# A change to a kernel

A Trainium2 kernel in raw Bass. Each change is traced through the code before it is run; then its result is given, and at the end why.

## The inputs

From the reference program:

~~~python
D_MODEL = 2048
BATCH = 1
SEQ = 256
DEPTH = 1
CHUNK = 64
SSM_EXPAND = 2
D_INNER = SSM_EXPAND * D_MODEL
SSM_HEAD_DIM = 64
SSM_HEADS = D_INNER // SSM_HEAD_DIM
SSM_GROUPS = 8
SSM_STATE = 128
CONV_K = 4
CONV_DIM = D_INNER + 2 * SSM_GROUPS * SSM_STATE
ATT_HEAD_DIM = 64
ATT_HEADS = D_MODEL // ATT_HEAD_DIM
ATT_KV_HEADS = 8
WINDOW = 128
WINDOW_CHUNKS = WINDOW // CHUNK
REL_BUCKETS = 32
REL_MAX_DIST = 128
D_FF = 4 * D_MODEL
EPS = 1e-6
Z_OFF = 0
XBC_OFF = Z_OFF + D_INNER
DT_OFF = XBC_OFF + CONV_DIM
Q_OFF = DT_OFF + SSM_HEADS
K_OFF = Q_OFF + ATT_HEADS * ATT_HEAD_DIM
V_OFF = K_OFF + ATT_KV_HEADS * ATT_HEAD_DIM
GA_OFF = V_OFF + ATT_KV_HEADS * ATT_HEAD_DIM
GB_OFF = GA_OFF + D_MODEL
IN_COLS = GB_OFF + D_MODEL
kernel_name = 'hybrid_ssd_swa_sink_encoder'
_drawn_inputs = setup_inputs
def setup_inputs(seed: int = 0) -> dict:
    key = jax.random.key(seed)
    ks = jax.random.split(key, 20)
    f32 = jnp.float32
    def nrm(k, shape, fan_in):
        return jax.random.normal(k, shape, f32) * (fan_in ** -0.5)
    x = jax.random.normal(ks[0], (BATCH, SEQ, D_MODEL), f32)
    rel_table = jax.random.normal(ks[1], (REL_BUCKETS, ATT_HEADS), f32) * 0.5
    norm1_w = 1.0 + 0.05 * jax.random.normal(ks[2], (DEPTH, D_MODEL), f32)
    w_in = nrm(ks[3], (DEPTH, D_MODEL, IN_COLS), D_MODEL)
    conv_w = nrm(ks[4], (DEPTH, CONV_K, CONV_DIM), CONV_K)
    conv_b = 0.02 * jax.random.normal(ks[5], (DEPTH, CONV_DIM), f32)
    dt0 = jnp.exp(jax.random.uniform(ks[6], (DEPTH, SSM_HEADS), f32,
                                     math.log(1e-3), math.log(1e-1)))
    dt_bias = dt0 + jnp.log(-jnp.expm1(-dt0))
    a_log = jnp.log(jax.random.uniform(ks[7], (DEPTH, SSM_HEADS), f32, 1.0, 16.0))
    d_skip = 1.0 + 0.05 * jax.random.normal(ks[8], (DEPTH, SSM_HEADS), f32)
    ssm_norm_w = 1.0 + 0.05 * jax.random.normal(ks[9], (DEPTH, D_INNER), f32)
    sinks = 0.5 * jax.random.normal(ks[10], (DEPTH, ATT_HEADS), f32)
    w_proj_ssm = nrm(ks[11], (DEPTH, D_INNER, D_MODEL), D_INNER)
    w_proj_attn = nrm(ks[12], (DEPTH, ATT_HEADS * ATT_HEAD_DIM, D_MODEL), ATT_HEADS * ATT_HEAD_DIM)
    w_out = nrm(ks[13], (DEPTH, D_MODEL, D_MODEL), D_MODEL)
    norm2_w = 1.0 + 0.05 * jax.random.normal(ks[14], (DEPTH, D_MODEL), f32)
    w_up = nrm(ks[15], (DEPTH, D_MODEL, D_FF), D_MODEL)
    w_down = nrm(ks[16], (DEPTH, D_FF, D_MODEL), D_FF)
    final_norm_w = 1.0 + 0.05 * jax.random.normal(ks[17], (D_MODEL,), f32)
    return {'x': x, 'rel_table': rel_table, 'norm1_w': norm1_w, 'w_in': w_in,
            'conv_w': conv_w, 'conv_b': conv_b, 'dt_bias': dt_bias, 'a_log': a_log,
            'd_skip': d_skip, 'ssm_norm_w': ssm_norm_w, 'sinks': sinks,
            'w_proj_ssm': w_proj_ssm, 'w_proj_attn': w_proj_attn, 'w_out': w_out,
            'norm2_w': norm2_w, 'w_up': w_up, 'w_down': w_down,
            'final_norm_w': final_norm_w}
def setup_inputs(seed=0):
    import zlib
    import numpy as np
    out = dict(_drawn_inputs(seed))
    spreads = {}
    factors = {'conv_b': 4.045, 'd_skip': 9.565, 'sinks': 8.0}
    for name, (base, spread) in spreads.items():
        noise = np.random.default_rng([zlib.crc32(name.encode()), seed]).standard_normal(out[name].shape)
        drawn = base * np.exp(spread * noise) if base else spread * noise
        out[name] = jnp.asarray(drawn.astype(out[name].dtype))
    for name, factor in factors.items():
        out[name] = (out[name] * factor).astype(out[name].dtype)
    return out
~~~

## The kernel

This version passes the check below. Parts that the changes do not touch are left out, as marked.

~~~python
from contextlib import ExitStack
import numpy as np
import concourse.bass as bass
from concourse import mybir
F32 = mybir.dt.float32
F32R = mybir.dt.float32r
ALU = mybir.AluOpType
ACT = mybir.ActivationFunctionType
AX = mybir.AxisListType
P = 128
T = 256
TB = T // P
D = 2048
DI = 4096
L = 64
NCH = T // L
SSM_H, SSM_G, NST = 64, 8, 128
HPG = SSM_H // SSM_G
ATT_H, KV, HD = 32, 8, 64
WIN = 2 * L
BUCKETS, MAX_DIST = 32, 128
DFF = 8192
EPS = 1e-6
# ... lines 24 to 32 left out
IN_COLS = GB_OFF + D
CW = 512
KT = D // P
KPU = 2
# ... lines 37 to 42 stand in the diff
C_CONVB = C_CONVW + 4 * CONV_T
C_N1 = C_CONVB + CONV_T
C_N2 = C_N1 + KT
C_SSMN = C_N2 + KT
# ... lines 47 to 53 left out
SW = 3 * P
K_ONES = K_MASK + SW
K_ALL = K_ONES + P
LINE = 192
# ... lines 58 to 62 left out
    def along(self, coef, reg):
        return Lin(self.c, self.terms + ((coef, reg),))
# ... lines 65 to 72 left out
    def val(self):
        v = self.c
        for k, r in self.terms:
            v = r * k + v
        return v
def at(base, step, i):
    return Lin(base + step * i) if isinstance(i, int) else Lin(base).along(step, i)
def cut_at_off(i, size, off):
    return slice(off + i * size, off + (i + 1) * size) if isinstance(i, int) else bass.ds(i * size + off, size)
def cut_at(i, size):
    return slice(i * size, (i + 1) * size) if isinstance(i, int) else bass.ds(i * size, size)
class Chunk:
    def __init__(self, unit, units, number):
        self.unit = unit
        self.units = units
        self.end = unit + units
        self.bank = number.mod(2)
        self.turn = number.over(2)
        self.left = self.turn + 1
DT_UNITS = 2
# ... lines 93 to 98 left out
U_OUT = U_MERGE + 4 * MERGE_U - 2 * UPC
U_MLP = U_OUT + 4 * UPC
HALF_U = 8 * UPC + 4 * 2 * UPC
N_BC, N_Q, N_X, N_MERGE, N_OUT, N_MLP, HALF_N = 2, 6, 10, 28, 42, 46, 12
# ... lines 103 to 113 left out
def gb_chunk(j):
    return Chunk(at(U_MERGE - UPC, MERGE_U, j), UPC, at(N_MERGE - 1, 4, j))
def ssm_chunk(j):
    return Chunk(at(U_MERGE, MERGE_U, j), 2 * UPC, at(N_MERGE, 4, j))
def att_chunk(j):
    return Chunk(at(U_MERGE + 2 * UPC, MERGE_U, j), UPC, at(N_MERGE + 1, 4, j))
# ... lines 120 to 127 left out
def joined(a, b):
    return {u: a.get(u, []) + b.get(u, []) for u in sorted({*a, *b})}
def next_ga(j):
    return Chunk(at(U_MERGE + 3 * UPC, MERGE_U, j), UPC, at(N_MERGE + 2, 4, j))
def next_gb(j):
    return Chunk(at(U_MERGE + 4 * UPC, MERGE_U, j), UPC, at(N_MERGE + 3, 4, j))
# ... lines 134 to 146 stand in the diff
    ctx = ExitStack()
    with ctx:
        def sb(name, shape, dt=F32, stack=ctx):
            return stack.enter_context(nc.sbuf_tensor(name, shape, dt))
        def sem(name):
            return ctx.enter_context(nc.semaphore(name))
# ... lines 153 to 166 stand in the diff
        kdup = sb("kdup", [P, KV, L + T], stack=mix)
        v_win = sb("v_win", [P, NCH, CW], stack=mix)
        bias_g = sb("bias_g", [P, 4, WIN], stack=mix)
# ... lines 170 to 181 left out
        cb_g = sb("cb_g", [P, SW], stack=mix)
        smx = sb("smx", [P, 5, 8], stack=mix)
        mix.close()
# ... lines 185 to 190 stand in the diff
        zs = xc
        sq = xdt[:, :, :].rearrange("p b (j t) -> p (b j) t", t=T)
        ms_g, rstd_g = sq[:, 2, :], sq[:, 3, :]
        mrg = ExitStack()
        y_lo = sb("y_lo", [P, 32, T], F32R, stack=mrg)
        att_lo = sb("att_lo", [P, KT, T], F32R, stack=mrg)
        sga = sb("sga", [P, TB, CW], stack=mrg)
        sgb = sb("sgb", [P, TB, CW], stack=mrg)
        y_hi = sb("y_hi", [P, 32, T], F32R, stack=mrg)
# ... lines 200 to 211 stand in the diff
        acc = [ctx.enter_context(nc.psum_tensor(f"acc{n}", [P, 2, 512], F32)) for n in range(2)]
        mp = ctx.enter_context(nc.psum_tensor("mp", [P, 4, 512], F32))
# ... lines 214 to 223 stand in the diff
        line_done, line_copied, skew_stored = sem("line_done"), sem("line_copied"), sem("skew_stored")
        pads_ready, kv_copied, kv_spread = sem("pads_ready"), sem("kv_copied"), sem("kv_spread")
        q_copied = sem("q_copied")
        xraw_ready, conv_step, conv_done, silu_done = sem("xraw_ready"), sem("conv_step"), sem("conv_done"), sem("silu_done")
# ... lines 228 to 234 left out
        gate_step, gated, squared, sumsq_done = sem("gate_step"), sem("gated"), sem("squared"), sem("sumsq_done")
        cb_step, fold_step, folded = sem("cb_step"), sem("fold_step"), sem("folded")
        gn_step, ms_ready, gn_ln, rstd0_ready, y_out = sem("gn_step"), sem("ms_ready"), sem("gn_ln"), sem("rstd0_ready"), sem("y_out")
        y_hi_done, y_lo_done, att_lo_done = sem("y_hi_done"), sem("y_lo_done"), sem("att_lo_done")
# ... lines 239 to 254 stand in the diff
                    sp.wait_ge(lo_ready, (n + (1 - RING)).val())
                sp.dma_start(raw[:, slot, :].rearrange("p (k c) -> p k c", k=src.shape[1]), src).then_inc(loaded[slot], 16)
            def chunk(ch, w, col, row0=0):
                for u in range(ch.units):
                    r = row0 + u * KPU * P
                    rows = w[r:r + KPU * P] if isinstance(r, int) else w[bass.ds(r, KPU * P)]
                    src = rows[:, col:col + CW] if isinstance(col, int) else rows[:, bass.ds(col, CW)]
# ... lines 262 to 286 left out
            with sp.Fori(0, 2) as half:
                with sp.Fori(0, 4) as pair:
                    for j in range(2):
# ... lines 290 to 299 stand in the diff
            pool.memset(v_win[0:L, 0, :], 0.0).then_inc(pads_ready, 1)
            pool.memset(xraw[:, :, 0:3], 0.0).then_inc(pads_ready, 1)
            def group_qkv(g):
                pool.tensor_copy(q_g[:, :, :], qatt[:, cut_at(g, 2), :]).then_inc(qkv_ready, 1)
# ... lines 304 to 323 left out
                group_qkv(g + 1)
            group(SSM_G - 1)
            for p in range(4):
# ... lines 327 to 332 stand in the diff
                for u in range(count):
                    for hook in (hooks or {}).get(u, ()):
                        hook()
                    m = n + u
                    slot = m.mod(RING)
                    act.wait_ge(loaded[slot], (m.over(RING) + 1).times(16).val())
                    if m.c >= RING:
                        act.wait_ge(unit_used, (m + (1 - RING)).val())
                    act.activation(w_hi[:, slot, :], raw[:, slot, :], ACT.Copy).then_inc(hi_ready, 1)
            def wait_full(ch):
# ... lines 343 to 374 stand in the diff
                act.wait_ge(line_copied, 1)
                src = bass.AP(line_sb.tensor, line_sb.offset, [list(line_sb.ap[0]), [0, L], [1, LINE]])
                act.dma_start(bias_skew, src).then_inc(skew_stored, 16)
            def dt_bias():
                act.wait_ge(unit_used, DT_UNITS)
                act.activation(dtw[:, 0, :], mp[0:SSM_H, 0, 0:T], ACT.Identity,
                               bias=cols[0:SSM_H, C_DTB:C_DTB + 1]).then_inc(dt_act, 1)
                act.activation(smx[0:SSM_H, 0, 0:1], cols[0:SSM_H, C_ALOG:C_ALOG + 1], ACT.Exp).then_inc(dt_act, 1)
            def dt_exp():
                act.wait_ge(dt_step, 2)
                act.activation(dtw[:, 2, :], dtw[:, 1, :], ACT.Exp).then_inc(dt_act, 1)
            def dt_ln():
# ... lines 387 to 393 left out
            def load_decays(g):
                for n in range(2):
                    for half in range(2):
                        first = g * HPG + 4 * n
                        src = decay_rows[half, first:first + 4] if isinstance(first, int) else decay_rows[half, bass.ds(first, 4)]
                        src = bass.AP(src.tensor, src.offset, [[0, L], [SW, 4], [1, SW]])
# ... lines 400 to 502 left out
            def gate(ch, dst):
                wait_full(ch)
                act.activation(dst, acc[ch.bank][:, :, :], ACT.Sigmoid).then_inc(chunk_free[ch.bank], 1)
            def cut_y(part):
# ... lines 507 to 513 left out
                else:
                    dst, src = att_hi[:, cut_at(part - 8, 4), :], qatt[:, cut_at(part - 8, 4), :]
# ... lines 516 to 522 left out
            def merge_gates(j, last):
                cut_chunk(ssm_chunk(j), {3: [lambda: gate(gb_chunk(j), sgb[:, :, :])]})
                cut_chunk(att_chunk(j))
                if not last:
                    cut_chunk(next_ga(j))
                    def gate_a():
                        act.wait_ge(chunk_free[0], ssm_chunk(j).left.val())
                        gate(next_ga(j), sga[:, :, :])
                    def sgb_used():
                        act.wait_ge(mg_done, at(2, 2, j).val())
# ... lines 533 to 554 stand in the diff
                    tiles = bass.ds(pair * 8 + 4 * j, 4)
                def relu_():
                    wait_full(ch)
                    act.activation(relu[:, :, :], banks(ch), ACT.Relu).then_inc(chunk_free[ch.bank], 1)
                    act.wait_ge(chunk_free[ch.bank], ch.left.val())
                def square_():
                    act.activation(relu2[:, :, :], relu[:, :, :], ACT.Square).then_inc(relu_sq, 1)
                    act.wait_ge(relu_sq, (q + 1).val())
                def hi_():
                    act.activation(hT_hi[:, tiles, :], relu2[:, :, :], ACT.Copy).then_inc(hT_hi_done, 1)
# ... lines 565 to 581 stand in the diff
                for u in range(count):
                    for hook in (hooks or {}).get(u, ()):
                        hook()
                    m = n + u
                    slot = m.mod(RING)
                    dve.wait_ge(hi_ready, (m + 1).val())
                    dve.tensor_tensor(w_lo[:, slot, :], raw[:, slot, :], w_hi[:, slot, :], ALU.subtract).then_inc(lo_ready, 1)
            def wait_full(ch):
# ... lines 590 to 624 stand in the diff
            def dt_a():
                dve.wait_ge(dt_act, 2)
                v = dtw[:, 0, :]
# ... lines 628 to 765 left out
                def gate():
                    dve.wait_ge(chunk_free[1], z.left.val())
                    dve.wait_ge(gate_step, at(4, 4, g).val())
                    dve.tensor_tensor(yg, yg, zs[:, :, :], ALU.mult).then_inc(gated, 1)
# ... lines 770 to 807 left out
            def merge(j, last):
                ssm, att = ssm_chunk(j), att_chunk(j)
                def mcols(b):
                    return merged[:, b, cut_at(j, CW)]
                def ssm_part():
# ... lines 813 to 816 left out
                def att_part():
                    wait_full(att)
                    dve.wait_ge(chunk_free[1], att.turn.val())
                    for b in range(TB):
                        dve.tensor_tensor(sgb[:, b, :], acc[1][:, b, :], sgb[:, b, :], ALU.mult).then_inc(mg_step if b == 0 else chunk_free[1], 1)
                    dve.wait_ge(chunk_free[0], ssm.left.val())
# ... lines 823 to 855 stand in the diff
                    tiles = bass.ds(pair * 8 + 4 * j, 4)
                def run():
# ... lines 858 to 878 stand in the diff
                if ch.turn.c > 0:
                    pe.wait_ge(chunk_free[ch.bank], ch.turn.val())
            def token_major(ch, hi, lo, hooks=None):
                nk = ch.units * KPU
                start_chunk(ch)
                for u in range(ch.units):
# ... lines 885 to 887 left out
                    slot = m.mod(RING)
                    pe.wait_ge(lo_ready, (m + 1).val())
                    for kk in range(KPU):
                        k = u * KPU + kk
                        wh, wl = (w[:, slot, kk * CW:(kk + 1) * CW] for w in (w_hi, w_lo))
                        for b in range(TB):
                            bs = slice(b * P, (b + 1) * P)
                            o = acc[ch.bank][:, b, :]
                            pe.matmul(o, hi[:, k, bs], wh, start=(k == 0), stop=False)
# ... lines 897 to 903 stand in the diff
                        hook()
                    m = ch.unit + u
                    slot = m.mod(RING)
                    pe.wait_ge(lo_ready, (m + 1).val())
                    for kk in range(KPU):
                        k = u * KPU + kk
# ... lines 910 to 933 stand in the diff
                    ws = slice(kk * P, (kk + 1) * P)
                    o = mp[:, 0, 0:T]
                    pe.matmul(o, w_hi[:, u, ws], st_hi[:, k, :], start=(k == 0), stop=False)
                    pe.matmul(o, w_hi[:, u, ws], st_lo[:, k, :], start=False, stop=False)
                    mm = pe.matmul(o, w_lo[:, u, ws], st_hi[:, k, :], start=False, stop=(k == KT - 1))
                mm.then_inc(unit_used, 1)
            pe.wait_ge(table_loaded, 32)
            pe.matmul(mp[0:ATT_H, 3, 0:LINE], relt_sb, onehot_sb, start=True, stop=True).then_inc(line_done, 1)
            feature_major(K_CHUNK)
            def dt_transposes():
                pe.wait_ge(dt_ready, 1)
                for n, tile in enumerate((8, 9)):
                    for blk in range(TB):
                        mm = pe.transpose(mp[:, 2, (2 * n + blk) * SSM_H:(2 * n + blk + 1) * SSM_H],
                                          dtw[:, tile, blk * P:(blk + 1) * P], ident[0:SSM_H, 0:SSM_H])
                mm.then_inc(dtT_done, 1)
            token_major(V_CHUNK, st_hi, st_lo)
            feature_major(bc_chunk(0), {3: [dt_transposes]})
            for j in range(1, 4):
                feature_major(bc_chunk(j))
            feature_major(q_chunk(0))
            def cb_products(groups):
                def run():
                    pe.wait_ge(silu_done, 4)
                    pe.wait_ge(tmcols_ready, 1)
                    pe.wait_ge(line_copied, 1)
                    for g in groups:
                        if g >= 4:
                            pe.wait_ge(cbm_ready, g - 3)
                        b_, c_ = bc[:, g, :], bc[:, SSM_G + g, :]
                        pe.matmul(mp[:, g % 4, 0:T], b_[:, 0:P], c_, start=True, stop=True)
                        pe.matmul(mp[:, g % 4, T:SW], b_[:, P:T], c_[:, P:T], start=True, stop=True).then_inc(cb_done, 1)
# ... lines 966 to 971 left out
            def group(g):
# ... lines 973 to 1009 left out
                def weighted_values():
                    pe.wait_ge(pT_copied, (it + 1).val())
                    for c in range(NCH):
                        for e in range(2):
                            o = mp[e * HD:(e + 1) * HD, 0, :].rearrange("p (t q) -> p t q", t=2)[:, :, c * L:(c + 1) * L]
                            pt = probsT[:, e, :].rearrange("p (b t q) -> p b t q", b=2, t=2)[:, c // 2, :, (c % 2) * L:(c % 2 + 1) * L]
                            mm = pe.matmul(o, v_g[:, c, :], pt, start=True, stop=True)
# ... lines 1017 to 1025 left out
            feature_major(z_chunk(0), part(group(0), 0))
            with pe.Fori(0, SSM_G - 1) as g:
                feature_major(next_x(g), part(group(g), UPC))
                feature_major(next_z(g), joined(part(group(g), 2 * UPC), part(group(g + 1), 0)))
# ... lines 1030 to 1036 stand in the diff
                    token_major(next_ga(j), st_hi, st_lo)
                    token_major(next_gb(j), st_hi, st_lo)
# ... lines 1039 to 1057 stand in the diff
    nb = BUCKETS // 2
    ret = (rel > 0).astype(np.int32) * nb
    n = np.abs(rel)
# ... lines 1061 to 1064 left out
def kernel(x, rel_table, norm1_w, w_in, conv_w, conv_b, dt_bias, a_log, d_skip, ssm_norm_w, sinks,
# ... lines 1066 to 1075 left out
    cols = np.concatenate([
# ... lines 1077 to 1081 left out
    consts = np.concatenate([np.eye(P, dtype=np.float32), tri, one, tri, one], axis=1)
# ... lines 1083 to 1101 left out
~~~

## The check

Each version is built for the chip and then run in the instruction-level simulator with its race detector on. The run must end, and the outputs must be finite and agree with the reference within bounds. A version can fail by a data race, a semaphore race, a deadlock, NaN or inf, wrong values, a read of memory that it has not written, or a refusal by the build. The simulator fills memory that was never written with NaN and refuses most reads of bytes that still belong to an earlier tile.

## Change 1, to the kernel above

~~~diff
--- before.py
+++ after.py
@@ -37,6 +37,7 @@
 UPC = KT // KPU
 RING = 4
 UE = KPU * CW
+MAIN, LAST = (slice(0, 3 * CW // 2), slice(3 * CW // 2, 3 * CW)), slice(3 * CW, D)
 MASKED = -1.0e30
 CONV_T = CONV_DIM // P
 C_CONVW = 0
@@ -134,13 +135,13 @@
 def out_chunk(j):
     return Chunk(Lin(U_OUT + j * UPC), UPC, Lin(N_OUT + j))
 def up_chunk(half, j, pair=None):
-    unit = Lin(U_MLP + j * UPC).along(HALF_U, half)
-    number = Lin(N_MLP + j).along(HALF_N, half)
+    unit = at(U_MLP + j * UPC, HALF_U, half)
+    number = at(N_MLP + j, HALF_N, half)
     if pair is not None:
         unit, number = unit.along(2 * UPC, pair), number.along(2, pair)
     return Chunk(unit, UPC, number)
 def down_chunk(half, j):
-    return Chunk(Lin(U_MLP + (8 + 2 * j) * UPC).along(HALF_U, half), 2 * UPC, Lin(N_MLP + 8 + j).along(HALF_N, half))
+    return Chunk(at(U_MLP + (8 + 2 * j) * UPC, HALF_U, half), 2 * UPC, at(N_MLP + 8 + j, HALF_N, half))
 def build(nc, x, w_in, w_ssm, w_att, w_out, w_up, w_down, rel_table, fnorm, cols_in, consts_in, onehot_in, out):
     decay_rows = nc.dram_tensor("decay_rows", (2, SSM_H, SW), F32).ap()
     bias_skew = nc.dram_tensor("bias_skew", (ATT_H, L, LINE), F32).ap()
@@ -153,14 +154,17 @@
         raw = sb("raw", [P, RING, UE])
         w_hi = sb("w_hi", [P, RING, UE], F32R)
         w_lo = sb("w_lo", [P, RING, UE], F32R)
-        st_hi = sb("st_hi", [P, KT, T], F32R)
-        st_lo = sb("st_lo", [P, KT, T], F32R)
         cols = sb("cols", [P, C_ALL])
         consts = sb("consts", [P, K_ALL])
-        stat = sb("stat", [P, 16])
+        stat = sb("stat", [P, 24])
+        sums = stat[:, 0:8].rearrange("p (b n) -> p b n", b=TB)
+        ms, root, rstd_1, newton, rstd, rstd_sq = (stat[:, n:n + TB] for n in range(8, 20, 2))
         ident = consts[:, K_ID:K_ID + P]
         mask = consts[:, K_MASK:K_MASK + SW]
         ones = consts[:, K_ONES:K_ONES + P]
+        front = ExitStack()
+        st_hi = sb("st_hi", [P, KT, T], F32R, stack=front)
+        st_lo = sb("st_lo", [P, KT, T], F32R, stack=front)
         mix = ExitStack()
         y32 = sb("y32", [P, 32, T], stack=mix)
         qatt = sb("qatt", [P, KT, T], stack=mix)
@@ -185,6 +189,8 @@
         x_tm = y32[:, 0:16, :].rearrange("p (b j) t -> p b (j t)", b=TB)
         bc = y32[:, 0:16, :]
         dtw = y32[0:SSM_H, 16:32, :]
+        unread_x = y32[:, 16:20, :].rearrange("p j t -> p (j t)")
+        diag = y32[:, 20, :].rearrange("p (b t) -> p b t", b=TB)
         line_sb = y32[0:ATT_H, 31, 0:LINE]
         relt_sb = y32[0:BUCKETS, 30, 0:ATT_H]
         onehot_sb = y32[0:BUCKETS, 30, ATT_H:ATT_H + LINE]
@@ -200,12 +206,15 @@
         att_hi = sb("att_hi", [P, KT, T], F32R, stack=mrg)
         merged = sb("merged", [P, TB, D], stack=mrg)
         mrg.close()
+        front.close()
         mlp = ExitStack()
-        h_tm = sb("h_tm", [P, TB, D], stack=mlp)
-        u2 = sb("u2", [P, TB, D], stack=mlp)
         relu = sb("relu", [P, 4, T], stack=mlp)
         relu2 = sb("relu2", [P, 4, T], stack=mlp)
         fw = sb("fw", [P, D], stack=mlp)
+        out_sb = sb("out_sb", [P, TB, D], stack=mlp)
+        h_tm = sb("h_tm", [P, TB, D], stack=mlp)
+        up_hi = sb("up_hi", [P, KT, T], F32R, stack=mlp)
+        up_lo = sb("up_lo", [P, KT, T], F32R, stack=mlp)
         hT_hi = sb("hT_hi", [P, 32, T], F32R, stack=mlp)
         hT_lo = sb("hT_lo", [P, 32, T], F32R, stack=mlp)
         mlp.close()
@@ -214,10 +223,11 @@
         loaded = [sem(f"loaded{n}") for n in range(RING)]
         hi_ready, lo_ready, unit_used = sem("hi_ready"), sem("lo_ready"), sem("unit_used")
         chunk_free = [sem(f"chunk_free{n}") for n in range(2)]
-        x_loaded, small_loaded = sem("x_loaded"), sem("small_loaded")
+        x_loaded = [sem(f"x_loaded{n}") for n in range(2 * TB)]
+        small_loaded = sem("small_loaded")
         table_loaded = sem("table_loaded")
-        ss_ready, stat_step, rstd_ready, xn_ready = sem("ss_ready"), sem("stat_step"), sem("rstd_ready"), sem("xn_ready")
-        ln_ready, ln_step = sem("ln_ready"), sem("ln_step")
+        ss_ready, stat_step, rstd_ready, diag_ready = sem("ss_ready"), sem("stat_step"), sem("rstd_ready"), sem("diag_ready")
+        root_ready, rstd_sq_ready = sem("root_ready"), sem("rstd_sq_ready")
         tr_done, st_hi_done, st_lo_done = sem("tr_done"), sem("st_hi_done"), sem("st_lo_done")
         dt_step, dt_act, dt_ready = sem("dt_step"), sem("dt_act"), sem("dt_ready")
         dtT_done, tmcols_ready, rows_stored = sem("dtT_done"), sem("tmcols_ready"), sem("rows_stored")
@@ -239,16 +249,16 @@
         qkv_ready, mg_step, mg_done = sem("qkv_ready"), sem("mg_step"), sem("mg_done")
         h_loaded, h_step, fw_loaded = sem("h_loaded"), sem("h_step"), sem("fw_loaded")
         relu_done, relu_sq, hT_hi_done, hT_lo_done = sem("relu_done"), sem("relu_sq"), sem("hT_hi_done"), sem("hT_lo_done")
-        out_ready, stored = sem("out_ready"), sem("stored")
+        fw_applied, out_ready_act, out_ready_dve, stored = sem("fw_applied"), sem("out_ready_act"), sem("out_ready_dve"), sem("stored")
         def spread(ap, *dims):
             return bass.AP(ap.tensor, ap.offset, [list(ap.ap[0])] + [list(d) for d in dims])
         block = ctx.enter_context(nc.Block())
         @block.sync
         def _(sp):
-            sp.dma_start(x_tm[:, 0, :], x[0:P, :]).then_inc(x_loaded, 16)
-            sp.dma_start(x_tm[:, 1, :], x[P:T, :]).then_inc(x_loaded, 16)
-            sp.dma_start(cols[:, :], cols_in).then_inc(small_loaded, 16)
-            sp.dma_start(consts[:, :], consts_in).then_inc(small_loaded, 16)
+            for b in range(TB):
+                for half in range(2):
+                    cs = cut_at(half, D // 2)
+                    sp.dma_start(x_tm[:, b, cs], x[b * P:(b + 1) * P, cs]).then_inc(x_loaded[2 * b + half], 16)
             def unit(n, src):
                 slot = n.mod(RING)
                 if n.c >= RING:
@@ -290,10 +300,11 @@
                         chunk(up_chunk(half, j, pair), w_up, half * (8 * CW) + (pair * (2 * CW) + j * CW))
                 for j in range(4):
                     chunk(down_chunk(half, j), w_down, j * CW, half * (DFF // 2))
-            for b in range(TB):
-                sp.wait_ge(out_ready, b + 1)
-                sp.dma_start(out[b * P:(b + 1) * P, :], u2[:, b, :]).then_inc(stored, 16)
-            sp.wait_ge(stored, 16 * TB)
+            for ready, count, b, cs in ((out_ready_dve, 1, 0, LAST), (out_ready_act, 1, 0, MAIN[0]), (out_ready_dve, 2, 1, LAST),
+                                        (out_ready_act, 2, 0, MAIN[1]), (out_ready_dve, 3, 1, MAIN[0]), (out_ready_dve, 4, 1, MAIN[1])):
+                sp.wait_ge(ready, count)
+                sp.dma_start(out[b * P:(b + 1) * P, cs], out_sb[:, b, cs]).then_inc(stored, 16)
+            sp.wait_ge(stored, 16 * 6)
         @block.gpsimd
         def _(pool):
             pool.memset(kdup[:, :, 0:L], 0.0).then_inc(pads_ready, 1)
@@ -327,6 +338,12 @@
                 pool.wait_ge(y_hi_done, 8 + p + 1)
                 s = cut_at(p, 4)
                 pool.tensor_tensor(att_lo[:, s, :], qatt[:, s, :], att_hi[:, s, :], ALU.subtract).then_inc(att_lo_done, 1)
+            pool.wait_ge(fw_loaded, 16)
+            for j in range(3):
+                ch, cs = down_chunk(1, j), cut_at(j, CW)
+                pool.wait_ge(chunk_free[ch.bank], ch.left.val())
+                for b in range(TB):
+                    pool.tensor_tensor(out_sb[:, b, cs], h_tm[:, b, cs], fw[:, cs], ALU.mult).then_inc(fw_applied, 1)
         @block.scalar
         def _(act):
             def cut(n, count, hooks=None):
@@ -343,32 +360,36 @@
                 act.wait_ge(unit_used, ch.end.val())
             def cut_chunk(ch, hooks=None):
                 cut(ch.unit, ch.units, hooks)
-            def statistics(r, src):
-                for b in range(TB):
-                    act.activation(u2_like(r)[:, b, :], src[:, b, :], ACT.Square,
-                                   accum_out=stat[:, b:b + 1]).then_inc(ss_ready, 1)
-                act.wait_ge(stat_step, 4 * r + 1)
-                act.activation(stat[:, 4:6], stat[:, 2:4], ACT.Ln).then_inc(ln_step, 1)
-                act.wait_ge(ln_step, r + 1)
-                act.activation(stat[:, 6:8], stat[:, 4:6], ACT.Exp, scale=-0.5).then_inc(ln_ready, 1)
-            def u2_like(r):
-                return (y32[:, 16:32, :].rearrange("p (b j) t -> p b (j t)", b=TB), u2, u2)[r]
-            def stationary(r, wcol):
-                for kp in range(KT // 2):
+            def squares(before, dst, src, b, n):
+                if before:
+                    act.wait_ge(ss_ready, before)
+                act.activation(dst, src, ACT.Square, accum_out=sums[:, b, n:n + 1]).then_inc(ss_ready, 1)
+            def square_root(r):
+                act.wait_ge(stat_step, 6 * r + 2)
+                act.activation(root, ms, ACT.Sqrt).then_inc(root_ready, 1)
+            def stationary(r, kps, wcol, hi):
+                for kp in kps:
                     act.wait_ge(tr_done, 8 * r + kp + 1)
                     for j in range(2):
                         k = 2 * kp + j
                         src = mp[:, kp % 4, j * T:(j + 1) * T]
                         scale = 1.0 if wcol is None else cols[:, wcol + k:wcol + k + 1]
-                        ins = act.activation(st_hi[:, k, :], src, ACT.Copy, scale=scale)
-                        ins.then_inc(st_hi_done, 1)
-            act.wait_ge(x_loaded, 32)
-            statistics(0, x_tm)
-            act.wait_ge(small_loaded, 32)
+                        act.activation(hi[:, k, :], src, ACT.Copy, scale=scale).then_inc(st_hi_done, 1)
+            act.dma_start(cols[:, :], cols_in).then_inc(small_loaded, 16)
+            act.dma_start(consts[:, :], consts_in).then_inc(small_loaded, 16)
             act.dma_start(relt_sb, rel_table).then_inc(table_loaded, 16)
             act.dma_start(onehot_sb, onehot_in).then_inc(table_loaded, 16)
-            stationary(0, C_N1)
-            cut(Lin(0), DT_UNITS)
+            act.wait_ge(small_loaded, 32)
+            act.activation(stat[:, 20:21], ones[:, 0:1], ACT.Sqrt)
+            for b in range(TB):
+                for half in range(2):
+                    act.wait_ge(x_loaded[2 * b + half], 16)
+                    squares(2 * b + half, unread_x, x_tm[:, b, cut_at(half, D // 2)], b, half)
+            square_root(0)
+            cut(Lin(0), 1)
+            stationary(0, range(0, 4), C_N1, st_hi)
+            cut(Lin(1), 1)
+            stationary(0, range(4, 8), C_N1, st_hi)
             def bias_line():
                 act.wait_ge(line_done, 1)
                 act.activation(line_sb, mp[0:ATT_H, 3, 0:LINE], ACT.Copy).then_inc(line_copied, 1)
@@ -533,22 +554,28 @@
                     cut_chunk(next_gb(j), {3: [gate_a], 7: [sgb_used]})
             with act.Fori(0, 3) as j:
                 merge_gates(j, False)
-            merge_gates(3, True)
-            cut(out_chunk(0).unit, RING)
-            act.wait_ge(mg_done, 8)
-            for b in range(TB):
-                act.dma_start(h_tm[:, b, :], x[b * P:(b + 1) * P, :]).then_inc(h_loaded, 16)
-            act.dma_start(fw[:, :], fnorm.partition_broadcast(P)).then_inc(fw_loaded, 16)
-            stationary(1, None)
-            cut(out_chunk(0).unit + RING, UPC - RING)
+            def merged_part(j):
+                return [lambda: stationary(1, (2 * j, 2 * j + 1), None, st_hi)]
+            def load_h():
+                wait_full(ssm_chunk(3))
+                for b in range(TB):
+                    act.dma_start(h_tm[:, b, :], x[b * P:(b + 1) * P, :]).then_inc(h_loaded, 16)
+            cut_chunk(ssm_chunk(3), {3: [lambda: gate(gb_chunk(3), sgb[:, :, :])], 7: merged_part(0), 10: merged_part(1), 13: merged_part(2)})
+            cut_chunk(att_chunk(3), {3: [load_h]})
+            def row_squares(before, ch, j, unread):
+                act.wait_ge(chunk_free[ch.bank], ch.left.val())
+                for b in range(TB):
+                    squares(before + b, unread, h_tm[:, b, cut_at(j, CW)], b, j)
+            def h_squares(j):
+                return [lambda: row_squares((2 + j) * TB, out_chunk(j), j, hT_hi[:, 0:2, :].rearrange("p j t -> p (j t)"))]
+            def h_part(j):
+                return [lambda: stationary(2, (2 * j, 2 * j + 1), C_N2, up_hi)]
+            cut_chunk(out_chunk(0), {7: merged_part(3)})
             for j in range(1, 4):
-                cut_chunk(out_chunk(j))
-            act.wait_ge(chunk_free[1], out_chunk(3).left.val())
-            statistics(1, h_tm)
-            stationary(2, C_N2)
+                cut_chunk(out_chunk(j), {4: h_squares(j - 1), 7: h_part(j - 1)})
             def up_hooks(half, j, pair=None):
                 ch = up_chunk(half, j, pair)
-                q = Lin(j).along(8, half)
+                q = at(j, 8, half)
                 tiles = cut_at(j, 4)
                 if pair is not None:
                     q = q.along(2, pair)
@@ -565,17 +592,27 @@
                 def lo_done():
                     act.wait_ge(hT_lo_done, (q + 1).val())
                 return {3: [relu_], 4: [square_], 5: [hi_], 7: [lo_done]}
-            with act.Fori(0, 2) as half:
-                cut_chunk(up_chunk(half, 0))
+            def load_fw():
+                wait_full(out_chunk(3))
+                act.dma_start(fw[:, :], fnorm.partition_broadcast(P)).then_inc(fw_loaded, 16)
+            def out_squares(j):
+                return [lambda: row_squares((6 + j) * TB, down_chunk(1, j), j, relu2[:, 0:2, :].rearrange("p j t -> p (j t)"))]
+            for half in range(2):
+                cut_chunk(up_chunk(half, 0), {3: [load_fw], 4: h_squares(3), 5: [lambda: square_root(1)], 7: h_part(3)}
+                          if half == 0 else None)
                 with act.Fori(0, 3) as pair:
                     cut_chunk(up_chunk(half, 1, pair), up_hooks(half, 0, pair))
                     cut_chunk(up_chunk(half, 2, pair), up_hooks(half, 1, pair))
                 cut_chunk(up_chunk(half, 7), up_hooks(half, 6))
                 cut_chunk(down_chunk(half, 0), up_hooks(half, 7))
                 for j in range(1, 4):
-                    cut_chunk(down_chunk(half, j))
-            act.wait_ge(chunk_free[1], N_MLP // 2 + HALF_N)
-            statistics(2, h_tm)
+                    cut_chunk(down_chunk(half, j), {4: out_squares(j - 1)} if half == 1 else None)
+            out_squares(3)[0]()
+            square_root(2)
+            act.wait_ge(rstd_ready, 3)
+            act.wait_ge(fw_applied, 3 * TB)
+            for cs in MAIN:
+                act.activation(out_sb[:, 0, cs], out_sb[:, 0, cs], ACT.Copy, scale=rstd[:, 0:1]).then_inc(out_ready_act, 1)
         @block.vector
         def _(dve):
             def cut(n, count, hooks=None):
@@ -590,35 +627,41 @@
                 dve.wait_ge(unit_used, ch.end.val())
             def cut_chunk(ch, hooks=None):
                 cut(ch.unit, ch.units, hooks)
-            def statistics(r, src, dst):
-                dve.wait_ge(ss_ready, 2 * (r + 1))
-                dve.tensor_scalar(stat[:, 2:4], stat[:, 0:2], 1.0 / D, EPS, ALU.mult, ALU.add).then_inc(stat_step, 1)
-                dve.wait_ge(ln_ready, r + 1)
-                y0, ms, t = stat[:, 6:8], stat[:, 2:4], stat[:, 8:10]
-                dve.tensor_tensor(t, y0, y0, ALU.mult).then_inc(stat_step, 1)
-                dve.wait_ge(stat_step, 4 * r + 2)
-                dve.tensor_tensor(t, t, ms, ALU.mult).then_inc(stat_step, 1)
-                dve.wait_ge(stat_step, 4 * r + 3)
-                dve.tensor_scalar(t, t, -0.5, 1.5, ALU.mult, ALU.add).then_inc(stat_step, 1)
-                dve.wait_ge(stat_step, 4 * r + 4)
-                dve.tensor_tensor(stat[:, 10:12], y0, t, ALU.mult).then_inc(rstd_ready, 1)
+            def mean_squares(r, parts, count):
+                dve.wait_ge(ss_ready, count)
+                dve.tensor_reduce(ms, sums[:, :, 0:parts], AX.X, ALU.add).then_inc(stat_step, 1)
+                dve.wait_ge(stat_step, 6 * r + 1)
+                dve.tensor_scalar(ms, ms, 1.0 / D, EPS, ALU.mult, ALU.add).then_inc(stat_step, 1)
+            def reciprocal_root(r):
+                dve.wait_ge(root_ready, r + 1)
+                dve.reciprocal(rstd_1, root).then_inc(stat_step, 1)
+                dve.wait_ge(stat_step, 6 * r + 3)
+                for b in range(TB):
+                    y0 = rstd_1[:, b:b + 1]
+                    dve.tensor_scalar(newton[:, b:b + 1], y0, y0, ms[:, b:b + 1], ALU.mult, ALU.mult).then_inc(stat_step, 1)
+                dve.wait_ge(stat_step, 6 * r + 5)
+                dve.tensor_scalar(newton, newton, -0.5, 1.5, ALU.mult, ALU.add).then_inc(stat_step, 1)
+                dve.wait_ge(stat_step, 6 * r + 6)
+                dve.tensor_tensor(rstd, rstd_1, newton, ALU.mult).then_inc(rstd_ready, 1)
                 dve.wait_ge(rstd_ready, r + 1)
-                if dst is not None:
-                    for b in range(TB):
-                        dve.tensor_scalar(dst[:, b, :], src[:, b, :], stat[:, 10 + b:11 + b], None, ALU.mult).then_inc(xn_ready, 1)
-            def stationary(r, wcol):
-                for kp in range(KT // 2):
+            def stationary(r, kps, wcol, hi, lo):
+                for kp in kps:
+                    dve.wait_ge(st_hi_done, KT * r + 2 * kp + 2)
                     for j in range(2):
                         k = 2 * kp + j
                         src = mp[:, kp % 4, j * T:(j + 1) * T]
-                        dve.wait_ge(st_hi_done, KT * r + 2 * kp + 2)
                         scale = 1.0 if wcol is None else cols[:, wcol + k:wcol + k + 1]
-                        dve.scalar_tensor_tensor(st_lo[:, k, :], src, scale, st_hi[:, k, :],
+                        dve.scalar_tensor_tensor(lo[:, k, :], src, scale, hi[:, k, :],
                                                  ALU.mult, ALU.subtract).then_inc(st_lo_done, 1)
-            statistics(0, x_tm, x_tm)
+            mean_squares(0, 2, 2 * TB)
+            reciprocal_root(0)
             dve.wait_ge(small_loaded, 32)
-            stationary(0, C_N1)
-            cut(Lin(0), DT_UNITS)
+            for b in range(TB):
+                dve.tensor_scalar(diag[:, b, :], ident, rstd[:, b:b + 1], None, ALU.mult).then_inc(diag_ready, 1)
+            cut(Lin(0), 1)
+            stationary(0, range(0, 4), C_N1, st_hi, st_lo)
+            cut(Lin(1), 1)
+            stationary(0, range(4, 8), C_N1, st_hi, st_lo)
             def step(ins, s, count):
                 ins.then_inc(s, 1)
                 dve.wait_ge(s, count)
@@ -823,33 +866,45 @@
                     dve.wait_ge(chunk_free[1], att.left.val())
                     for b in range(TB):
                         dve.tensor_tensor(mcols(b), mcols(b), sgb[:, b, :], ALU.add).then_inc(mg_done, 1)
-                cut_chunk(ssm)
-                cut_chunk(att, {3: [ssm_part]})
-                if not last:
+                if last:
+                    def merged_part(n):
+                        return [lambda: stationary(1, (2 * n, 2 * n + 1), None, st_hi, st_lo)]
+                    cut_chunk(ssm, {7: merged_part(0), 10: merged_part(1), 13: merged_part(2)})
+                    cut_chunk(att, {3: [ssm_part]})
+                    cut_chunk(out_chunk(0), {3: [att_part], 7: merged_part(3)})
+                else:
+                    cut_chunk(ssm)
+                    cut_chunk(att, {3: [ssm_part]})
                     cut_chunk(next_ga(j), {3: [att_part]})
                     cut_chunk(next_gb(j))
-                else:
-                    cut(out_chunk(0).unit, RING - 1)
-                    att_part()
-                    cut(out_chunk(0).unit + (RING - 1), 1)
             with dve.Fori(0, 3) as j:
                 merge(j, False)
             merge(3, True)
-            stationary(1, None)
             def add_to_h(ch, j):
                 wait_full(ch)
                 for b in range(TB):
                     hs = h_tm[:, b, j * CW:(j + 1) * CW]
                     dve.tensor_tensor(hs, hs, acc[ch.bank][:, b, :], ALU.add).then_inc(h_step if b == 0 else chunk_free[ch.bank], 1)
-            cut(out_chunk(0).unit + RING, UPC - RING)
+            def h_part(j):
+                return [lambda: stationary(2, (2 * j, 2 * j + 1), C_N2, up_hi, up_lo)]
             dve.wait_ge(h_loaded, 32)
             for j in range(1, 4):
-                cut_chunk(out_chunk(j), {3: [lambda: add_to_h(out_chunk(j - 1), j - 1)]})
-            add_to_h(out_chunk(3), 3)
-            statistics(1, h_tm, u2)
-            stationary(2, C_N2)
+                cut_chunk(out_chunk(j), {3: [lambda: add_to_h(out_chunk(j - 1), j - 1)], 7: h_part(j - 1)})
+            def norm_2():
+                reciprocal_root(1)
+                dve.tensor_tensor(rstd_sq, rstd, rstd, ALU.mult).then_inc(rstd_sq_ready, 1)
+                dve.wait_ge(rstd_sq_ready, 1)
+            def add_mlp(half, j):
+                ch = down_chunk(half, j)
+                def run():
+                    wait_full(ch)
+                    for b in range(TB):
+                        hs = h_tm[:, b, j * CW:(j + 1) * CW]
+                        dve.scalar_tensor_tensor(hs, acc[ch.bank][:, b, :], rstd_sq[:, b:b + 1], hs,
+                                                 ALU.mult, ALU.add).then_inc(h_step if b == 0 else chunk_free[ch.bank], 1)
+                return [run]
             def cut_h(half, j, pair=None):
-                q = Lin(j).along(8, half)
+                q = at(j, 8, half)
                 tiles = cut_at(j, 4)
                 if pair is not None:
                     q = q.along(2, pair)
@@ -858,21 +913,28 @@
                     dve.wait_ge(hT_hi_done, (q + 1).val())
                     dve.tensor_tensor(hT_lo[:, tiles, :], relu2[:, :, :], hT_hi[:, tiles, :], ALU.subtract).then_inc(hT_lo_done, 1)
                 return {6: [run]}
-            with dve.Fori(0, 2) as half:
-                cut_chunk(up_chunk(half, 0))
+            for half in range(2):
+                if half == 0:
+                    cut_chunk(up_chunk(0, 0), {3: [lambda: add_to_h(out_chunk(3), 3)], 5: [lambda: mean_squares(1, 4, 6 * TB)],
+                                               6: [norm_2], 7: h_part(3)})
+                else:
+                    cut_chunk(up_chunk(1, 0), {3: add_mlp(0, 3)})
                 with dve.Fori(0, 3) as pair:
                     cut_chunk(up_chunk(half, 1, pair), cut_h(half, 0, pair))
                     cut_chunk(up_chunk(half, 2, pair), cut_h(half, 1, pair))
                 cut_chunk(up_chunk(half, 7), cut_h(half, 6))
                 cut_chunk(down_chunk(half, 0), cut_h(half, 7))
                 for j in range(1, 4):
-                    cut_chunk(down_chunk(half, j), {3: [lambda: add_to_h(down_chunk(half, j - 1), j - 1)]})
-                add_to_h(down_chunk(half, 3), 3)
-            statistics(2, h_tm, None)
-            dve.wait_ge(fw_loaded, 16)
+                    cut_chunk(down_chunk(half, j), {3: add_mlp(half, j - 1)})
+            add_mlp(1, 3)[0]()
+            mean_squares(2, 4, 10 * TB)
+            reciprocal_root(2)
             for b in range(TB):
-                dve.scalar_tensor_tensor(u2[:, b, :], h_tm[:, b, :], stat[:, 10 + b:11 + b], fw[:, :],
-                                         ALU.mult, ALU.mult).then_inc(out_ready, 1)
+                dve.scalar_tensor_tensor(out_sb[:, b, LAST], h_tm[:, b, LAST], rstd[:, b:b + 1], fw[:, LAST],
+                                         ALU.mult, ALU.mult).then_inc(out_ready_dve, 1)
+            dve.wait_ge(fw_applied, 3 * TB)
+            for cs in MAIN:
+                dve.tensor_scalar(out_sb[:, 1, cs], out_sb[:, 1, cs], rstd[:, 1:2], None, ALU.mult).then_inc(out_ready_dve, 1)
         @block.tensor
         def _(pe):
             def start_chunk(ch):
@@ -897,7 +959,7 @@
                             pe.matmul(o, hi[:, k, bs], wl, start=False, stop=False)
                             mm = pe.matmul(o, lo[:, k, bs], wh, start=False, stop=(k == nk - 1))
                     mm.then_inc(unit_used, 1)
-            def feature_major(ch, hooks=None):
+            def feature_major(ch, hooks=None, hi=st_hi, lo=st_lo):
                 start_chunk(ch)
                 for u in range(ch.units):
                     for hook in (hooks or {}).get(u, ()):
@@ -910,24 +972,28 @@
                         for t in range(4):
                             ws = slice(kk * CW + t * P, kk * CW + (t + 1) * P)
                             o = acc[ch.bank][:, t // 2, (t % 2) * T:(t % 2 + 1) * T]
-                            pe.matmul(o, w_hi[:, slot, ws], st_hi[:, k, :], start=(k == 0 and t % 2 == 0), stop=False, skip_group_check=True)
-                            pe.matmul(o, w_hi[:, slot, ws], st_lo[:, k, :], start=False, stop=False, skip_group_check=True)
-                            mm = pe.matmul(o, w_lo[:, slot, ws], st_hi[:, k, :], start=False, stop=(k == KT - 1), skip_group_check=True)
+                            pe.matmul(o, w_hi[:, slot, ws], hi[:, k, :], start=(k == 0 and t % 2 == 0), stop=False, skip_group_check=True)
+                            pe.matmul(o, w_hi[:, slot, ws], lo[:, k, :], start=False, stop=False, skip_group_check=True)
+                            mm = pe.matmul(o, w_lo[:, slot, ws], hi[:, k, :], start=False, stop=(k == KT - 1), skip_group_check=True)
                     mm.then_inc(unit_used, 1)
-            def transposes(r, src):
-                for kp in range(KT // 2):
+            def transposes(r, kps, src):
+                for kp in kps:
                     if kp >= 4:
                         pe.wait_ge(st_lo_done, KT * r + 2 * (kp - 3))
                     for j in range(2):
                         for b in range(TB):
                             k = 2 * kp + j
-                            mm = pe.transpose(mp[:, kp % 4, j * T + b * P:j * T + (b + 1) * P], src[:, b, k * P:(k + 1) * P], ident)
+                            o, block = mp[:, kp % 4, j * T + b * P:j * T + (b + 1) * P], src[:, b, k * P:(k + 1) * P]
+                            if r == 0:
+                                mm = pe.matmul(o, block, diag[:, b, :], start=True, stop=True)
+                            else:
+                                mm = pe.transpose(o, block, ident)
                     mm.then_inc(tr_done, 1)
-                pe.wait_ge(st_lo_done, KT * (r + 1))
             pe.wait_ge(small_loaded, 32)
-            pe.wait_ge(xn_ready, 2)
-            transposes(0, x_tm)
+            pe.wait_ge(diag_ready, TB)
+            transposes(0, range(KT // 2), x_tm)
             for u in range(DT_UNITS):
+                pe.wait_ge(st_lo_done, (u + 1) * KT // DT_UNITS)
                 pe.wait_ge(lo_ready, u + 1)
                 for kk in range(UE // P):
                     k = u * (UE // P) + kk
@@ -1030,7 +1096,13 @@
             token_major(ga_chunk(0), st_hi, st_lo, part(group(SSM_G - 1), UPC))
             token_major(gb_chunk(0), st_hi, st_lo)
             def merge(j, last):
-                token_major(ssm_chunk(j), y_hi, y_lo, {2 * p: [lambda p=p: pe.wait_ge(y_lo_done, p + 1)] for p in range(8)})
+                cut_parts = {2 * p: [lambda p=p: pe.wait_ge(y_lo_done, p + 1)] for p in range(8)}
+                if last:
+                    def merged_part(n):
+                        return [lambda: transposes(1, (2 * n, 2 * n + 1), merged)]
+                    pe.wait_ge(mg_done, 6)
+                    cut_parts = joined(cut_parts, {3: merged_part(0), 6: merged_part(1), 9: merged_part(2)})
+                token_major(ssm_chunk(j), y_hi, y_lo, cut_parts)
                 pe.wait_ge(att_lo_done, 4)
                 token_major(att_chunk(j), att_hi, att_lo)
                 if not last:
@@ -1039,19 +1111,30 @@
             with pe.Fori(0, 3) as j:
                 merge(j, False)
             merge(3, True)
-            pe.wait_ge(mg_done, 8)
-            transposes(1, merged)
-            for j in range(4):
-                token_major(out_chunk(j), st_hi, st_lo)
-            pe.wait_ge(xn_ready, 4)
-            transposes(2, u2)
-            with pe.Fori(0, 2) as half:
-                with pe.Fori(0, 4) as pair:
-                    for j in range(2):
-                        feature_major(up_chunk(half, j, pair))
+            def wait_lo(count):
+                return [lambda: pe.wait_ge(st_lo_done, count)]
+            def last_merged():
+                pe.wait_ge(mg_done, 8)
+                transposes(1, (6, 7), merged)
+            def h_transposes(j):
+                def run():
+                    ch = out_chunk(j)
+                    pe.wait_ge(chunk_free[ch.bank], ch.left.val())
+                    transposes(2, (2 * j, 2 * j + 1), h_tm)
+                return [run]
+            token_major(out_chunk(0), st_hi, st_lo, {0: wait_lo(KT + 12), 3: [last_merged], 6: wait_lo(2 * KT)})
+            for j in range(1, 4):
+                token_major(out_chunk(j), st_hi, st_lo, {3: h_transposes(j - 1)})
+            for half in range(2):
+                feature_major(up_chunk(half, 0), {0: wait_lo(2 * KT + 12), 3: h_transposes(3), 6: wait_lo(3 * KT)}
+                              if half == 0 else None, up_hi, up_lo)
+                with pe.Fori(0, 3) as pair:
+                    for j in range(1, 3):
+                        feature_major(up_chunk(half, j, pair), None, up_hi, up_lo)
+                feature_major(up_chunk(half, 7), None, up_hi, up_lo)
                 def all_h():
-                    pe.wait_ge(hT_lo_done, at(8, 8, half).val())
-                pe.wait_ge(hT_lo_done, at(7, 8, half).val())
+                    pe.wait_ge(hT_lo_done, 8 * (half + 1))
+                pe.wait_ge(hT_lo_done, 8 * half + 7)
                 for j in range(4):
                     token_major(down_chunk(half, j), hT_hi, hT_lo, {14: [all_h]} if j == 0 else None)
 def _t5_bucket(rel):
~~~

### Trace

1. The hunks, in order.
- `MAIN`, `LAST`: columns 0:768, 768:1536 and 1536:2048.
- `up_chunk`/`down_chunk`: `half` may now be a Python int.
- Allocations: `st_hi`/`st_lo` move to a closable stack `front`, `stat` grows to 24 columns, and `unread_x` and `diag` become views of `y32` tiles 16-19 and 20.
- The mlp tiles now lie over `st_hi`, `st_lo` and the mix area; `out_sb`, `up_hi` and `up_lo` are new.
- Semaphores: `x_loaded` becomes four; `diag_ready`, `root_ready`, `rstd_sq_ready`, `fw_applied` and two `out_ready` are new.
- SP: x in four pieces, six output DMAs.
- Pool: h times `fw` into `out_sb`.
- ACT: squares by parts, Sqrt, `stationary` over ranges of `kp`, interleaved with cuts.
- DVE: the same split, a reciprocal root, `diag`, and `rstd_sq` applied in `add_mlp`.
- PE: r=0 transposes become matmuls with `diag`. The end-of-`transposes` wait `pe.wait_ge(st_lo_done, KT * (r + 1))` goes. Waits move to the users, among them `(u + 1) * KT // DT_UNITS` in the dt loop.

2. Aliases of the mlp tiles. `st_hi` and `st_lo` take 16 KiB each. `relu` 4 + `relu2` 4 + `fw` 8 KiB cover `st_hi`, and `out_sb` covers `st_lo`. Counted from the mix start, `y_lo` is 0-32 KiB, `att_lo` 32-48, `sga` 48-52, `sgb` 52-56, `y_hi` 56-88, `att_hi` 88-104, `merged` 104-120. `h_tm` is 0-16, `up_hi` 16-32, `up_lo` 32-48, `hT_hi` 48-80, `hT_lo` 80-112. Does the h load hit `y_lo` too early? `load_h` runs `wait_full(ssm_chunk(3))` first, and only the ssm chunk reads `y_lo`: closed. Does `fw` hit a live `st_hi`? `load_fw` runs `wait_full(out_chunk(3))`, its last user: closed. `up_lo` over `att_lo` is first written in `h_part(0)`, behind a `tr_done` that PE gives after `att_chunk(3)`: closed.

3. Statistics counts. `ss_ready`: round 0 gives 4; h squares start at `(2 + j) * TB` and end at 12 = 6*TB; out squares end at 20 = 10*TB. `stat_step` per round: reduce 1, scale 2, reciprocal 3, two newton products 4 and 5, last scale 6. The waits `6 * r + 1, 2, 3, 5, 6` agree. The new scalars (`y0` and `ms[:, b:b + 1]`) are both fp32 [P,1], so they share one dtype, as the Trainium skill's VectorE page requires of a pair. Closed.

4. The start of PE, round 0. PE runs `transposes(0, range(KT // 2), x_tm)` for kp 0 to 7 into `mp[:, kp % 4, ...]`:
- kp 0..3: banks 0, 1, 2, 3, no wait.
- kp 4: bank 0, after `st_lo_done` >= 2, so kp 0 has been read.
- kp 5, 6, 7: banks 1, 2, 3, after 4, 6, 8.

Each kp fills all 512 columns of its bank. When kp 7 is issued, DVE has finished kp 0..3 only; kp 4's product sits in bank 0 with no proof that it was read.

5. The dt loop comes next on PE. Trip u=0: `pe.wait_ge(st_lo_done, (u + 1) * KT // DT_UNITS)` is 1*16//2 = 8, and `lo_ready` >= 1. The value 8 is already met by kp 7's own wait. `UE // P` = 1024/128 = 8, so k = 0..7, and those tiles of `st_hi`/`st_lo` are ready: as a wait for operands, 8 is right. But the output is `o = mp[:, 0, 0:T]`, bank 0 columns 0:256, with `start=(k == 0)`. That is exactly where kp 4, j 0 (tile k=8) lies.

6. Is kp 4 read before this by some other order? ACT order: `cut(Lin(0), 1)`, `stationary(0, range(0, 4), ...)`, `cut(Lin(1), 1)`, `stationary(0, range(4, 8), ...)`. So ACT reads bank 0 for kp 4 after `tr_done` >= 5 and after cutting unit 1. DVE reads it after `st_hi_done` >= 2*4+2 = 10, then raises `st_lo_done` to 9 and 10. PE would need `st_lo_done` >= 10 to know that both reads of bank 0 are over; it waits for 8.
`lo_ready` >= 1 comes from DVE's `cut(Lin(0), 1)`, ahead of its kp 0..3, so it orders nothing here. The wait at u=1 is 16, but by then u=0's 24 matmuls into bank 0 have been issued. Before the change, the deleted last line of `transposes` made PE wait for `st_lo_done` 16, all eight kp, before any dt matmul.

7. What this does. After kp 7's four products PE goes straight on to the dt matmul, while ACT may still have to cut unit 1 and then read kp 4, and DVE reads later still. The first dt matmul overwrites tile 8 with fp32 sums; ACT and DVE read the same partitions and columns with no semaphore between the write and the reads. The Trainium skill's PSUM page adds that a TensorE write and another engine's read in one bank and quadrant at once is a collision, and asks that PSUM be guarded by bank. The accesses are unordered in every schedule, whichever comes first.

8. The later `transposes`. r=1: PE first waits `mg_done` 6, and the hooks at units 3, 6, 9 produce kp 0..5 while ACT and DVE consume at 7, 10, 13. kp 4 and 5 wait for 18 and 20, given by the consumers at unit 7, which need only units below 7 cut: no cycle. `wait_lo(KT + 12)` = 28 covers k 0..11 (units 0..5), and the unit-6 hook waits for 32. r=2 starts after `wait_lo(2 * KT)`, so its banks are free, and nothing but transposes writes `mp` there. Closed.

9. The tail. Pool waits `chunk_free` for each down chunk before reading h; `fw_applied` reaches 6 = 3*TB, which ACT and DVE await before scaling `out_sb`. The LAST columns are written by DVE alone. The six stores wait counts 1, 1, 2, 2, 3, 4 on two semaphores, each raised by one engine, and 16*6 matches. Closed.

10. Weighing. Allocation, counts and hook order close. The one open place is met almost at once: dt unit 0 writes bank 0 of `mp` while kp 4's transposed tile there is unread, and the wait of 8 should cover reads that end at 10. No deadlock or build refusal precedes it on the printed lines. Wrong values would follow, but the race detector meets the unordered write and read first. Forecast: a data race in PSUM.

Verdict before the run: it fails with a data race (chance of passing: 4 in 100).

### Result

The version failed with a data race.

~~~text
PsumBankConflict: PSUM bank conflict (core 0): PE WRITE(mp) and the earlier Activation READ(mp) both use PSUM bank 4, partitions 0-31, and nothing orders them: the earlier instruction is Activation instruction #22 and engine PE is only synchronized with Activation instructions through #19.
Prior Instruction I-1700 : ACT Activation out=[dt.float32r@st_hi_set+2304:[[4096, 128], [1, 256]]] in=[dt.float32@mp_set+256:[[2048, 128], [1, 256]], 0, dt.float32@cols_set+249:[[370, 128], [1, 1]], 0] func=ActivationFunctionType.Copy  update:S[st_hi_done]++1
Current Instruction I-5784 :  PE Matmult wait:S[lo_ready]>=1 out=[dt.float32@mp_set:[[2048, 128], [1, 256]]] in=[dt.float32r@st_hi_set:[[4096, 128], [1, 256]], dt.float32r@w_hi_set:[[4096, 128], [1, 128]]] start_tensor_calc=True stop_tensor_calc=False tile_size=(128, 128) tile_position=(0, 0) 
~~~

## Trying a fix

Steps 4 to 7 found this. The message's PE Matmult, waiting `lo_ready` >= 1, writes `mp` columns 0:256; the Activation read at `st_hi` offset 2304 and `mp` offset 256 is k=9, kp 4, j 1. Bank 4 is `mp` bank 0. PE must await `st_lo_done` 10 first.

~~~diff
--- before.py
+++ after.py
@@ -994,5 +994,5 @@
             transposes(0, range(KT // 2), x_tm)
             for u in range(DT_UNITS):
-                pe.wait_ge(st_lo_done, (u + 1) * KT // DT_UNITS)
+                pe.wait_ge(st_lo_done, min((u + 1) * KT // DT_UNITS + 2, KT))
                 pe.wait_ge(lo_ready, u + 1)
                 for kk in range(UE // P):
~~~

The waits become 10 and 16. DVE gives 9 and 10 only after `st_hi_done` 10, so both engines' reads of kp 4 precede the first dt matmul. No cycle arises: units 0 and 1 lie below `RING`, so their cuts need no `unit_used`, and kp 4's transposes are already issued. Bank 3 is reused after 16. The later hooks were recounted and agree; a fault in left-out lines remains the main risk. Chance of passing: 85 in 100.

The patched version failed with a data race.

~~~text
RaceCondition: Single-core race (core 0)
READ(fw) without proper synchronization with prior op WRITE(fw) that updates fw_loaded to 16, but this READ only waited on fw_loaded >= 0. The prior op is SDMA packets on HWDGE queue of Activation (qActDynamicHW) engines 0,1,2,3,4,5,6,7,8,9,10,11,12,13,14,15 (#61 on engine 0).
Prior Instruction I-2956 : ACT DMACopy wait:S[unit_used]>=402 out=[dt.float32@fw_set:[[2048, 128], [1, 2048]]] in=[dt.float32@in_fnorm_set:[[0, 128], [1, 2048]]] queue=qActDynamicHW mode=Copy oob_is_err=True cce_op=AluOpType.bypass single_packet=False ant_dge_precooked=True  update:S[fw_loaded]+=16
[cut]
~~~

### A second try, on top of the first

The first cause held: its PSUM conflict is gone, and a second fault that it hid now shows. ACT's DMA writes `fw` and raises `fw_loaded` by 16; `unit_used` >= 402 is its wait from `load_fw`. Some reader of `fw` has waited only for 0. The message is cut before naming it, but the printed readers are two. Pool waits for 16 before its products. DVE multiplies by `fw[:, LAST]` behind `mean_squares(2, 4, 10 * TB)` and `reciprocal_root(2)`; neither waits on `fw_loaded`, and `fw_applied` is awaited only after that loop. Change 1 deleted `dve.wait_ge(fw_loaded, 16)` there. Step 9 looked at the stores and `fw_applied`, not at this operand. DVE needs its own wait before the LAST loop; moving the `fw_applied` wait up would also order the read, but would tie it to Pool's work.

~~~diff
--- before.py
+++ after.py
@@ -930,4 +930,5 @@
             mean_squares(2, 4, 10 * TB)
             reciprocal_root(2)
+            dve.wait_ge(fw_loaded, 16)
             for b in range(TB):
                 dve.scalar_tensor_tensor(out_sb[:, b, LAST], h_tm[:, b, LAST], rstd[:, b:b + 1], fw[:, LAST],
~~~

`fw_loaded` is raised by one DMA only, so 16 means that all of `fw` has landed. ACT issues it in the first up chunk, far ahead of DVE's tail, and it waits on nothing that DVE does there, so no cycle can form. No count or tile size changes. The run had built and passed the dt loop; what may remain is a fault met only in the last products or stores, or wrong values, but both recount cleanly. Chance of passing: 88 in 100.

The patched version passed the check.

The run confirms both waits together; the patched version was not run on a chip. The patch cures both faults. The second wait was tested with the first in place. The wait of 10 gives up the overlap that 8 allowed: dt unit 0 now starts only after ACT has cut unit 1 and both engines have read kp 4. Another place to mend is the dt product's bank: a bank of `acc` would keep that overlap, if `dt_bias` reads that bank and a wait stands before the bank's next use.

## Why change 1 failed

Two rules decide the case. PSUM is guarded by bank and quadrant, as step 7 has it, so a wait that makes operands ready does not by itself free the output bank. On a chip, concurrent access raises an error and corrupts reads, and an early matmul overwrites tile 8. Bytes that a DMA writes are ready only at its full completion count, by the skill's DMA page.

Before the change, the last line of `transposes`, `pe.wait_ge(st_lo_done, KT * (r + 1))`, held PE until all eight `kp` had been read, and `dve.wait_ge(fw_loaded, 16)` stood ahead of DVE's first read of `fw`.

The trace in hindsight. The forecast was right. Steps 5 and 6 decided it: a wait of 8 where the reads of bank 0 end at 10. The message names tile 9; the trace stressed tile 8, but its bank argument covers both.

Step 9's "Closed" is false: the deleted DMA wait was missed, and `fw_applied`, which Pool raises only after the load, is awaited by DVE after its LAST products. Step 10's "The one open place" is false for the same reason: there are two. The first fault hid the second, which the run of the first try showed; the patched version mends both.

To carry over. When a full wait on the readers of PSUM is split into partial waits, check each against the last accesses of the next output bank as well as against operand readiness; and match every deleted DMA wait to a remaining order before each use of the bytes.
